# A change to a kernel

A Trainium2 kernel in Tile. Each change is traced through the code before it is run; then its result is given, and at the end why.

## The inputs

From the reference program:

~~~python
D_MODEL = 1024
BATCH = 1
SEQ = 256
DEPTH = 1
GRID_W = 64
CTX_LEN = 256
HEAD_DIM = 64
ROPE_THETA = 10000.0
NORM_EPS = 1e-6
F32 = jnp.float32
A_HEADS = 4
A_QK = HEAD_DIM
A_V = 2 * HEAD_DIM
A_QBLOCK = 128
B_HEADS = 4
B_DK = HEAD_DIM // 2
B_DV = HEAD_DIM
B_GATE_RANK = 16
B_GATE_TAU = 16.0
B_CHUNK = 64
C_HEADS = 4
C_DH = HEAD_DIM
NA_ROWS = 8
NA_COLS = 16
A_WIDTH = A_HEADS * A_V
B_WIDTH = B_HEADS * B_DV
C_WIDTH = C_HEADS * C_DH
MIX_WIDTH = A_WIDTH + B_WIDTH + C_WIDTH
IN_SIZES = (A_HEADS * 2 * A_QK, A_HEADS * 2 * A_QK, A_WIDTH,
            B_HEADS * B_DK, B_HEADS * B_DK, B_WIDTH, B_WIDTH, 2 * B_GATE_RANK,
            C_WIDTH, C_WIDTH, C_WIDTH)
IN_WIDTH = sum(IN_SIZES)
N_GROUPS = 4
EXPERTS_PER_GROUP = 8
N_EXPERTS = N_GROUPS * EXPERTS_PER_GROUP
TOP_K = 2
EXPERT_HIDDEN = 512
MOE_BLOCK = 128
DEPTH_2 = 2
CHUNK = 64
Q_BLOCK = 128
EPS = 1e-6
A_HEADS_2 = 8
A_NOPE = 64
A_ROPE = 32
A_VDIM = 64
A_QLORA = 256
A_KVLORA = 128
B_DIM = 64
POOL_CH = 64
def setup_inputs(seed=0):
    out = dict(first_inputs(seed))
    for name, value in second_inputs(seed + 1).items():
        if name != "x":
            out[name + "_2"] = value
    return out
def setup_inputs(seed=0):
    import zlib
    import numpy as np
    out = dict(_drawn_inputs(seed))
    spreads = {}
    factors = {'diff_sub_g': 3.909,
     'gla_b_decay': 3.305,
     'gla_norm_g': 5.83,
     'na_rel_bias': 50.343,
     'b_router_group': 7.248,
     'b_router_expert': 3.128,
     'q_norm_g_2': 3.09,
     'kv_norm_g_2': 3.105,
     'b_group_2': 8.0,
     'b_expert_2': 2.843,
     'final_g_2': 21.352,
     'pool_scale_2': 3.116}
    for name, (base, spread) in spreads.items():
        noise = np.random.default_rng([zlib.crc32(name.encode()), seed]).standard_normal(out[name].shape)
        drawn = base * np.exp(spread * noise) if base else spread * noise
        out[name] = jnp.asarray(drawn.astype(out[name].dtype))
    for name, factor in factors.items():
        out[name] = (out[name] * factor).astype(out[name].dtype)
    return out
~~~

## The kernel

This version passes the check below. Parts that the changes do not touch are left out, as marked.

~~~python
import math
from contextlib import ExitStack
import numpy as np
import concourse.bass as bass
import concourse.tile as tile
from concourse import mybir
from concourse._compat import with_exitstack
F32 = mybir.dt.float32
F32R = mybir.dt.float32r
I32 = mybir.dt.int32
AF = mybir.ActivationFunctionType
OP = mybir.AluOpType
# ... lines 13 to 23 left out
SEQ_A = "A k0 B s0 s1 C k1 t0 D i0 E t1 F i1 t2 G p0 H t3 p1"
# ... lines 25 to 30 left out
class Block:
    def __init__(self, kind, first, n, at=0, spare=False):
        self.kind, self.first, self.n, self.at, self.spare = kind, first, n, at, spare
        self.width = 128 // n
def _plan(start, statics, wide, early, wides, pairs, late):
    lead = statics // wide
# ... lines 37 to 39 left out
    blocks = [Block("static", start + wide * i, wide) for i in range(lead)] + quads[:early]
    for r, halves in enumerate(wides):
        blocks += [Block("rank", r, 1, 128 * i) for i in range(halves)]
    blocks += [Block("rank", len(wides) + 2 * i, 2) for i in range(pairs)] + quads[early:]
    main = len(blocks)
    blocks += [Block("rank", len(cap) + 2 * i, 2, spare=True) for i in range(SPARE // 2)]
    return start, statics, lead, blocks, main, len(cap), cap
PLAN = {1: _plan(8, 4, 2, 3, (2, 1), 2, 2), 2: _plan(8, 8, 4, 0, (), 4, 4)}
# ... lines 48 to 56 left out
def _consts_main():
    i_ = np.arange(128)
    ident = np.eye(128)
# ... lines 60 to 70 left out
    for k in (1, 2):
        st0, ns, lead, _, _, nr, cap = PLAN[k]
# ... lines 73 to 75 left out
        pad[:32, 24 + k] = 128 // (ns // lead) * static
        pad[:32, 72 + 32 * k:72 + 32 * k + nr] = np.array(cap)[None, :]
    return np.concatenate([ident, strict, iota1, rev8, pad], 1).astype(np.float32)
CM = {"ident": (0, 128), "strict": (128, 256), "iota1": (256, 512), "rev8": (512, 520), "key1": (520, 521),
# ... lines 80 to 82 left out
N_CM = 712
# ... lines 84 to 94 left out
    same = (u // 64) == (s // 64)
# ... lines 96 to 123 left out
    st = np.concatenate([s0, s1], 1)
# ... lines 125 to 135 left out
C2 = {"cos": (0, 256), "sin": (256, 512), "mla": (512, 896), "st": (896, 1280), "neg": (1280, 1664),
      "tri": (1664, 1792), "band": (1792, 1792 + 4 * 384)}
VEC = {}
def _vec_slots():
# ... lines 140 to 146 stand in the diff
N_VEC = _vec_slots()
def layout(inputs):
    g = {k: np.asarray(v) for k, v in inputs.items()}
    a = {}
    a["x"] = g["x"].reshape(256, 1024)
    a["ctx"] = g["ctx"].reshape(2, 128, 1024).transpose(1, 0, 2).reshape(128, 2048)
    wm = g["w_mod"][0]
    a["wmod"] = wm[:, 2048:].reshape(8, 128, 2, 2048).transpose(2, 0, 1, 3)
    a["wmod0"] = wm[:, :2048].reshape(8, 128, 2, 8, 128).transpose(3, 1, 0, 2, 4)
    bg = np.zeros((128, 2, 512), np.float32)
    bm = g["b_mod"][0].reshape(3, 4, 512)[1:]
    for i in range(4):
        bg[32 * i:32 * i + 2] = bm[None, :, i]
    a["bg"] = bg.reshape(128, 1024)
# ... lines 161 to 166 left out
    a["win"] = np.stack([w[:, order[n]].reshape(8, 128, 256).transpose(1, 0, 2) for n in WIN_BLOCKS])
# ... lines 168 to 170 left out
    a["wgb"] = wg.reshape(8, 128, 64).transpose(1, 0, 2)
# ... lines 172 to 174 left out
        wd[32 * d + 16] = g["gla_b_decay"][0, d]
    a["wdec"] = wd
    a["wout"] = g["w_out"][0].reshape(2, 4, 128, 2, 512).transpose(3, 0, 2, 1, 4).reshape(4, 128, 4, 512)
    a["up1"] = g["w_expert_up"][0].reshape(32, 4, 2, 128, 1024).transpose(0, 1, 3, 2, 4)
# ... lines 179 to 185 stand in the diff
        wr.append(np.concatenate([g["w_group_2"][l], g["w_expert_2"][l]], 1))
        br.append(np.concatenate([g["b_group_2"][l], g["b_expert_2"][l]]))
    wr = [r.reshape(8, 128, 36).transpose(1, 0, 2).reshape(128, 288) for r in wr]
    a["wr1"] = wr[0]
    win2, wuq2, wsm2 = [], [], []
    for l in range(2):
        w = g["w_in_2"][l]
        kr = np.tile(np.arange(384, 416), 4)
        blocks = [np.arange(0, 256), np.concatenate([np.arange(256, 384), kr])]
        blocks += [np.arange(416 + 256 * i, 416 + 256 * (i + 1)) for i in range(4)]
        win2.append(np.stack([w[:, b].reshape(8, 128, 256).transpose(1, 0, 2) for b in blocks]))
        uq = g["w_uq_2"][l].reshape(256, 8, 96)
        nope = uq[:, :, :64].reshape(256, 512)
# ... lines 199 to 201 left out
        wuq2.append(np.concatenate([nope, rope.reshape(256, 256)], 1).reshape(2, 128, 768).transpose(1, 0, 2))
        ukv = g["w_ukv_2"][l].reshape(128, 8, 128)
# ... lines 204 to 206 left out
        pw = pw.reshape(2, 128, 128).transpose(1, 0, 2).reshape(128, 256)
        wsm2.append(np.concatenate([ukv[:, :, :64].reshape(128, 512), ukv[:, :, 64:].reshape(128, 512), pw,
                                    wr[1 + l]], 1))
    a["win2"], a["wuq2"], a["wsm2"] = np.stack(win2), np.stack(wuq2), np.stack(wsm2)
    a["wout2"] = g["w_out_2"].reshape(2, 2, 4, 128, 2, 512).transpose(0, 4, 1, 3, 2, 5).reshape(2, 4, 128, 4, 512)
    v = np.zeros((128, N_VEC), np.float32)
    def put(name, arr):
        o0, o1 = VEC[name]
        v[:arr.shape[0], o0:o1] = arr
    def col(vec):
        return vec.reshape(-1, 128).T
# ... lines 218 to 223 stand in the diff
    put("ggla", np.tile(g["gla_norm_g"][0], 2)[:, None])
    one = np.zeros((128, 1), np.float32)
    one[16] = one[48] = 1.0
    put("one", one)
    a["br"] = np.stack(br).reshape(1, 108)
    for l in range(2):
        put(f"n1g{l}", col(g["norm1_g_2"][l]))
        put(f"n2g{l}", col(g["norm2_g_2"][l]))
        put(f"qg{l}", col(g["q_norm_g_2"][l]))
        put(f"kvg{l}", col(g["kv_norm_g_2"][l]))
# ... lines 234 to 240 stand in the diff
    dc = np.clip(c[None, :] - c[:, None], -15, 15) + 15
    st = np.clip(c - 8, 0, 48)
    ok = (c[None, :] >= st[:, None]) & (c[None, :] < st[:, None] + 16)
    idx = np.where(ok, dr * 31 + dc, 15 * 31)
    rp = np.concatenate([g["na_rel_bias"][0].reshape(4, 15 * 31), np.full((4, 1), NEG, np.float32)], 1)
    a["bias"] = rp[:, idx].reshape(4, 2, 128, 256).transpose(2, 0, 1, 3)
    a["cm"], a["c1"], a["c2"] = _consts_main(), _consts_first(), _consts_second()
# ... lines 248 to 250 left out
class Stream:
    def __init__(self, nc, pool, slots, queue=None):
        self.nc, self.pool, self.free = nc, pool, list(slots)
        self.queue = queue or nc.sync
        self.specs, self.ready = [], []
        self.want, self.held = 0, []
        self.kinds = {}
    def unit(self, slot, dt=F32):
        u = Unit()
        u.slot = slot
        if self.kinds.get(slot, (None,))[0] != dt:
# ... lines 262 to 264 left out
    def add(self, src, dst=None):
        self.specs.append((src, dst))
    def pump(self):
        while self.specs:
            src, dst = self.specs[0]
            if dst is not None:
                self.queue.dma_start(dst, src)
                self.specs.pop(0)
                continue
            if not self.free:
                return
            if callable(src):
# ... lines 277 to 288 stand in the diff
    def reserve(self, n):
        self.want += n
    def borrow(self, dt=F32):
        return self.unit(self.held.pop(0), dt)
    def release(self, *units):
        for u in units:
            if self.want:
                self.want -= 1
                self.held.append(u.slot)
            else:
                self.free.append(u.slot)
        self.pump()
class K:
    pass
def _flat1(ap):
    n = len(ap.shape)
    ap = ap.rearrange("e p a b -> (e p) a b") if n == 4 else ap.rearrange("e p a -> (e p) a")
    return _flat(ap)
def _flat(ap):
    n = len(ap.shape)
# ... lines 309 to 313 left out
def hybrid_kernel(ctx: ExitStack, tc: tile.TileContext, A, out, dbg=None):
    nc = tc.nc
    pe, act, dve, pool = nc.tensor, nc.scalar, nc.vector, nc.gpsimd
    cons = ctx.enter_context(tc.tile_pool(name="cons", bufs=1))
    ringp = ctx.enter_context(tc.tile_pool(name="ringp", bufs=1))
    ctx.enter_context(tc.manual_schedule())
    def dump(name, ap):
        if dbg is not None and name in dbg:
            nc.gpsimd.dma_start(dbg[name], ap)
    def mark(label):
        if dbg is not None and "_mark" in dbg:
            dbg["_mark"](label)
    S = Stream(nc, ringp, range(RING - LENT - 1))
    lent = [S.unit(RING - LENT + i, F32R if i < 8 else F32) for i in range(LENT)]
    X = Unit()
    def take_x(u):
        X.u, X.t = u, u.t.rearrange("p (a d) -> p a d", a=2)
    take_x(S.unit(RING - LENT - 1))
    vecs = cons.tile([128, N_VEC], F32, name="vecs")
    cm = cons.tile([128, N_CM], F32, name="cm")
    S.add(A["vecs"], vecs)
    S.add(A["x"].rearrange("(a p) d -> p a d", p=128), X.t)
    S.add(A["cm"], cm)
    S.add(A["ctx"])
    S.add(_flat(A["wmod0"][0]))
    def stream_first(wgb, small):
        S.add(_flat(A["win"][0]))
        S.add(_flat(A["wgb"]), wgb)
        for u in range(1, 8):
            S.add(_flat(A["wmod0"][u]))
        for src, dst in small:
            S.add(src, dst)
        S.add(A["c1"])
        for b in range(1, 12):
            S.add(_flat(A["win"][b]))
            if 2 <= b < 10:
                S.add(A["wmod"][0, b - 2])
            if b == 9:
                S.add(A["bg"])
        S.add(_flat(A["bias"]))
        for u in range(8):
            S.add(A["wmod"][1, u])
        for u in range(4):
            S.add(_flat(A["wout"][u]))
    routes = {}
    def expert(R, u):
# ... lines 360 to 365 stand in the diff
        rank = blk.first + i
        def get():
            if key not in routes:
                return None
            R = routes[key]
            ap = _flat1(src[bass.ds(expert(R, rank), 1)][(slice(None),) + sub])
            if rank < 2:
                return ap
            if "n" not in R.regs:
                nr = PLAN[key[0]][5]
                R.regs["n"] = nc.values_load(R.info[0:1, nr + SPARE + 1:nr + SPARE + 2], engines=[ENG.SP], min_val=0,
                                             max_val=32)
            return ap, R.regs["n"] > rank
        return get
    def add_moe(key, ups, dns, nu, nd):
        _, _, lead, blocks, NL, _, _ = PLAN[key[0]]
# ... lines 382 to 400 stand in the diff
                if b == 0:
                    S.add(A["c2"][:, 0:1792])
                if b == 1:
                    S.add(_flat(A["wuq2"][l]))
                    S.add(A["wsm2"][l])
            S.add(A["c2"][:, 1792:])
# ... lines 407 to 413 stand in the diff
        return cm[:, CM[n][0]:CM[n][1]]
    ident = cmc("ident")
    ones = cons.tile([128, 128], F32, name="ones")
    dve.memset(ones, 1.0)
# ... lines 418 to 432 left out
    def inv_root(wk, v, n, tag, tiles=None):
# ... lines 434 to 451 left out
    def transpose_cols(ps, src, dst, scale, bias, off):
        for dp in range(4):
            pt = bank(ps)
            for i in range(2):
                for a in range(2):
                    pe.transpose(pt[:, i * 256 + a * 128:i * 256 + (a + 1) * 128],
                                 src[:, a, (2 * dp + i) * 128:(2 * dp + i + 1) * 128], ident)
            for i in range(2):
# ... lines 460 to 462 left out
                if i == 0:
                    if bias is None:
                        act.activation(o, s, AF.Copy, scale=scale[:, dt:dt + 1])
                    else:
                        act.activation(o, s, AF.Identity, scale=scale[:, dt:dt + 1], bias=bias[:, dt:dt + 1])
                elif bias is None:
                    dve.tensor_scalar(o, s, scale[:, dt:dt + 1], None, op0=OP.mult)
                else:
                    dve.tensor_scalar(o, s, scale[:, dt:dt + 1], bias[:, dt:dt + 1], op0=OP.mult, op1=OP.add)
# ... lines 472 to 478 left out
    def blk(t, a, hf):
        return t[:, a, hf * 512:(hf + 1) * 512]
    def inv_rms(wk, ss, n, shape, tag):
        r = wk.tile(shape, F32, name="rs" + tag)
        act.activation(r, ss, AF.Ln, scale=1.0 / n, bias=epst)
# ... lines 484 to 495 left out
    def out_begin(ps, mixT, order):
        O = K()
        O.mixT, O.order, O.n = mixT, order, 0
        O.us = [S.take() for _ in range(4)]
# ... lines 500 to 510 left out
    def out_route(kind, O, E, finish, wr, brow, xT, tmp, spent):
        ss = cons.tile([128, 6], F32, name="ss")
        def finished(po, a, sl, j):
            finish(a, sl, po)
            act.activation(po, X.t[:, a, sl], AF.Square, scale=1.0 / 32, accum_out=ss[:, j:j + 1])
# ... lines 516 to 520 left out
        R.nh = 2 if kind == 1 else 1
        ps = R.es.enter_context(tc.tile_pool(name="psM" + E.name, bufs=1, space=PSUM))
        R.hu, R.lu = S.borrow(F32R), S.borrow(F32R)
# ... lines 524 to 529 left out
        R.mm = lambda: tag("mm", bufs=4 - R.nh)
        R.up = lambda: tag("up", R.nh * 512)
        R.y = [None] * 4
        def start_y(j):
            R.y[j] = bank(E.ps, "po" if j < 2 else "tr")
            pe.matmul(R.y[j], lhsT=ident, rhs=X.t[:, j // 2, j % 2 * 512:j % 2 * 512 + 512], start=True, stop=False,
                      skip_group_check=True)
        def group(a, c0, n, j):
            po = R.mm()[:, 0:n]
# ... lines 539 to 541 left out
        def trans(a, k0, n, on_act):
            pt = bank(E.ps, "tr")
            for j in range(n):
                k = k0 + j
                pe.transpose(pt[:, j * 128:(j + 1) * 128], X.t[:, a, k * 128:(k + 1) * 128], ident)
# ... lines 547 to 572 left out
        def choose(a):
# ... lines 574 to 581 left out
            rev8 = cmc("rev8").rearrange("p (g e) -> p g e", g=1).to_broadcast(s8)
            rev4 = cmc("rev8")[:, 0:4]
            dve.reduce_max(gm, lg, axis=AX.X)
            dve.reduce_max(m1, le, axis=AX.X)
            dve.scalar_tensor_tensor(ogf, lg, gm, rev4, op0=OP.is_equal, op1=OP.mult)
            dve.tensor_tensor(o1, le, m1.to_broadcast(s8), op=OP.is_equal)
            dve.reduce_max(gb, ogf, axis=AX.X)
            dve.tensor_mul(o1, o1, rev8)
            dve.tensor_scalar(ogf, ogf, gb, None, op0=OP.is_equal)
            dve.reduce_max(mb, o1, axis=AX.X)
            dve.tensor_mul(rg, rev8, og.to_broadcast(s8))
            dve.tensor_tensor(o1, o1, mb.to_broadcast(s8), op=OP.is_equal)
# ... lines 594 to 668 left out
    def first_phase():
        with ExitStack() as es:
            wk = es.enter_context(tc.tile_pool(name="wkA", bufs=1))
# ... lines 672 to 679 left out
            lam = spareq[:, 256:384].rearrange("p (a b) -> p a b", a=2)
# ... lines 681 to 694 left out
            blocks = []
# ... lines 696 to 725 left out
            xn = b1.t.rearrange("p (a d) -> p a d", a=2)
# ... lines 727 to 765 left out
            def h_piece(dt):
                hf = wh.tile([128, 512], F32, name="hf", bufs=2)
                for i in range(2):
                    sl = slice(i * 256, (i + 1) * 256)
                    act.activation(hf[:, sl], xrs[dt // 4][:, dt % 4, sl], AF.Identity, scale=G1[:, dt, i:i + 1],
                                   bias=modT[:, 0, dt, i:i + 1])
# ... lines 772 to 987 left out
            st, kj, at = [None, None], {}, {}
# ... lines 989 to 1080 left out
            bias = Unit()
# ... lines 1082 to 1257 left out
    def moe_phase(kind, l, R, final=None):
        _, _, lead, blocks, NL, NR, _ = PLAN[kind]
        NS = NR + SPARE
        hid = 512 if kind == 1 else 256
        nf = hid // 128
        uw = 2 * hid
        nh = uw // 512
        key = (kind, l)
        with ExitStack() as es:
            wx = es.enter_context(tc.tile_pool(name=f"wkX{kind}{l}", bufs=1))
            wk = es.enter_context(tc.tile_pool(name=f"wkM{kind}{l}", bufs=1))
            es.callback(R.es.close)
            mm, y = R.mm, R.y
            mark("route")
            scale = G2 if kind == 1 else vec(f"n2g{l}")
            bias = None
            if kind == 1:
                bias = wx.tile([128, 8], F32, name="bias2")
# ... lines 1276 to 1286 left out
            def sel_p(g):
                P = wk.tile([128, 2, 256], F32R, name="P")
                i = 2 * g
                while i < min(2 * g + 2, len(blocks)):
                    blk, m = blocks[i], 1
                    if i == 2 * g and i + 1 < len(blocks) and blk.at == 0:
                        nxt = blocks[i + 1]
                        if (nxt.kind, nxt.n, nxt.at, nxt.first) == (blk.kind, blk.n, 0, blk.first + blk.n):
                            m = 2
                    n, w, c = m * blk.n, blk.width, (i - 2 * g) * 128
                    sh = [128, n, w]
                    io = iota[:, blk.at:blk.at + w].rearrange("p (o r) -> p o r", o=1).to_broadcast(sh)
                    tab = rpm if blk.kind == "static" else R.rp
                    for a in range(2):
                        src = tab[:, a, blk.first:blk.first + n]
                        dve.tensor_tensor(P[:, a, c:c + n * w].rearrange("p (e r) -> p e r", e=n), io,
                                          src.rearrange("p (e o) -> p e o", o=1).to_broadcast(sh), op=OP.is_equal)
# ... lines 1304 to 1306 left out
            def sel_g(g):
                P = grp[g][0].bitcast(F32)
                p = mm()
                pair = blocks[2 * g:2 * g + 2]
                for b, blk in enumerate(pair):
                    tab, w = (R.Gf if blk.kind == "static" else R.G), blk.width
                    for e in range(blk.n):
                        o = p[w * e:w * e + w, 2 * b:2 * b + 2]
                        c = 128 * b + w * e
                        for a in range(2):
                            pe.matmul(o, lhsT=P[:, a, c:c + w], rhs=tab[:, a, blk.first + e], start=(a == 0),
                                      stop=(a == 1))
                nb = len(pair)
# ... lines 1320 to 1322 left out
            def gather(g, dp):
                P, _, xg = grp[g]
                p = mm()
# ... lines 1326 to 1334 left out
                for i in range(2):
                    dt = 2 * dp + i
                    o = p[:, i * 256:(i + 1) * 256]
                    s, b = scale[:, dt:dt + 1], (bias[:, dt:dt + 1] if kind == 1 else 0.0)
                    if i == 0:
                        act.activation(xg[:, dt], o, AF.Identity if kind == 1 else AF.Copy, scale=s, bias=b)
                    elif kind == 1:
# ... lines 1342 to 1356 left out
            dve.tensor_scalar(key1, cn, 32.0, cmc(f"key{kind}")[0:32], op0=OP.mult, op1=OP.subtract)
            dve.tensor_scalar(kd, ident[0:32, 0:32], key1, None, op0=OP.mult)
            def rank_experts():
                p = mm()
# ... lines 1361 to 1365 left out
                dve.reduce_sum(rank, cmp, axis=AX.X)
                dve.tensor_scalar(ind[:, 0:NR], cmc("dyn")[0:32, 0:NR], rank, None, op0=OP.is_equal)
                dve.tensor_mul(caps, ind[:, 0:NR], cmc(f"cap{kind}")[0:32, 0:NR])
                dve.reduce_sum(capv, caps, axis=AX.X)
                dve.tensor_add(capv, capv, cmc(f"off{kind}")[0:32])
                dve.tensor_scalar(th, cmc(f"thr{kind}")[0:32], capv, cn, op0=OP.add, op1=OP.is_lt)
                dve.reduce_sum(nu[:, 0:1], th, axis=AX.X)
                dve.tensor_scalar(nu[:, 1:2], key1, 0.5, None, op0=OP.is_gt)
            def place_units():
                pu = mm()
                pe.matmul(pu[0:32, 0:1], lhsT=strict[0:32, 0:32], rhs=nu[:, 0:1], start=True, stop=True)
                pe.matmul(pu[0:1, 4:6], lhsT=ones[0:32, 0:1], rhs=nu, start=True, stop=True)
                for a in range(2):
                    pe.transpose(pu[0:32, 128 + a * 128:256 + a * 128], rpm[:, a], ident)
# ... lines 1380 to 1383 left out
                R.rT = wk.tile([32, 256], F32, name="yh")
# ... lines 1385 to 1393 left out
            def gates():
                dg = wx.tile(s4, F32, name="dg")
                dve.tensor_sub(dg, lg, gm.to_broadcast(s4))
# ... lines 1397 to 1401 left out
                dve.reduce_sum(pg.rearrange("p a x o -> p a (x o)"), dg.rearrange("p a g o -> p a (g o)"), axis=AX.X)
                w1 = wx.tile(s4, F32, name="w1")
                dve.tensor_scalar(w1, e2, 1.0, None, op0=OP.add)
                dve.tensor_mul(w1, w1, pg.to_broadcast(s4))
# ... lines 1406 to 1408 left out
                dve.tensor_mul(o1, o1, w1.to_broadcast(s8))
                dve.tensor_mul(o2, o2, e2.to_broadcast(s8))
# ... lines 1411 to 1415 left out
                dve.tensor_copy(R.Gf[:, :, :, 0], cmc("tok").rearrange("p (a o) -> p a o", o=1).to_broadcast([128, 2, 32]))
            def publish():
                pq = mm()
# ... lines 1419 to 1421 left out
                routes[key] = R
                S.pump()
            def tables():
                pq = mm()
                for a in range(2):
# ... lines 1427 to 1430 left out
                    pe.transpose(pq[0:32, 256 + a * 128:384 + a * 128], R.Gd[:, a], ident)
# ... lines 1432 to 1435 left out
            def unit_gates():
                pw = mm()
# ... lines 1438 to 1442 left out
                dve.tensor_copy(R.G[:, :, :, 0], cmc("tok").rearrange("p (a o) -> p a o", o=1).to_broadcast([128, 2, NS]))
            st = {}
            per = 2 if kind == 1 else 4
            def shared(p):
                return p < len(blocks) and blocks[p].at > 0
            class Ring:
# ... lines 1449 to 1451 left out
                def units(self, p, tag, n):
                    if shared(p):
                        return self.kept.pop(tag)
                    if (p, tag) == (lead - 1, "down") and self.S is S:
                        return self.kept.pop("ahead")
                    us = [self.S.take() for _ in range(n)]
                    if (p, tag) == (lead - 2, "down") and self.S is S:
                        self.kept["ahead"] = [self.S.take() for _ in range(n)]
# ... lines 1460 to 1462 left out
                def done(self, p, us):
                    if not shared(p + 1):
                        self.S.release(*us)
                def up(self, p, dt, hf):
                    if dt % per == 0 and hf == 0:
                        self.us = self.units(p, ("up", dt), blocks[p].n)
                    return [u.t.rearrange("p (k c) -> p k c", k=per)[:, dt % per, hf * 512:(hf + 1) * 512]
                            for u in self.us]
                def up_done(self, p, dt):
                    if dt % per == per - 1:
                        self.done(p, self.us)
                def down(self, p, f, hf):
# ... lines 1475 to 1480 stand in the diff
                    self.done(p, self.ds)
            def reload(p, slots):
                sub = Stream(nc, ringp, slots, pool)
                sub.kinds = S.kinds
                first = blocks[p].first
                es = [nc.values_load(R.info[0:1, u:u + 1], engines=[ENG.Pool], min_val=0, max_val=31)
                      for u in (first, first + 1)]
                ups, dns = (A["up1"], A["dn1"]) if kind == 1 else (A["gu2"][l], A["dn2"][l])
                for src, n in ((ups, 8 // per), (dns, nf // 2)):
                    for i in range(n):
                        for e in es:
                            sub.add(_flat1(src[bass.ds(e, 1)][:, i]))
                sub.pump()
                return Ring(sub)
            def pair_mm(out, x_of, ws, start, stop):
                w = 128 // len(ws)
                for e, wt in enumerate(ws):
                    pe.matmul(out[w * e:w * e + w], lhsT=x_of(w * e, w * e + w), rhs=wt, start=start, stop=stop)
            def up(p, src, hooks=()):
# ... lines 1500 to 1503 left out
                for h in hooks.get(-1, ()):
                    h()
                for dt in range(8):
                    for hf in range(nh):
                        pair_mm(pu[:, hf * 512:(hf + 1) * 512], lambda a, b: xg[:, dt, c + a:c + b], src.up(p, dt, hf),
                                dt == 0, dt == 7)
                    src.up_done(p, dt)
                    for h in hooks.get(dt, ()):
# ... lines 1512 to 1517 left out
            def tr(p):
                s = st[p]
                pt = mm()
                for f in range(nf):
                    pe.transpose(pt[:, f * 128:(f + 1) * 128], s.hd[:, f * 128:(f + 1) * 128], ident)
                s.hT = wk.tile([128, nf, 128], F32, name="hdT")
                act.activation(s.hT.rearrange("p f s -> p (f s)"), pt[:, 0:hid], AF.Copy)
# ... lines 1525 to 1527 left out
            def split_y(p, hf, pd):
                s = st[p]
                end = p == NL - 1 and hf == 1
                yh = wk.tile([128, 512], F32R, name="P" if end else "yh")
                yl = wk.tile([128, 512], F32R, name="xg" if end else "yl")
                if kind == 1:
                    dve.scalar_tensor_tensor(pd, pd, s.gt, gmod[:, hf * 512:(hf + 1) * 512], op0=OP.mult, op1=OP.mult)
                    act.activation(yh, pd, AF.Copy)
                    dve.tensor_sub(yl, pd, yh.bitcast(F32))
                else:
                    act.activation(yh, pd, AF.Copy, scale=s.gt)
                    dve.scalar_tensor_tensor(yl, pd, s.gt, yh.bitcast(F32), op0=OP.mult, op1=OP.subtract)
                s.y[hf] = (yh, yl)
            def down(p, src):
                s = st[p]
                s.y, pds = {}, {}
                last = p == NL - 1
                m = 2 if last else nf
                for z in range(0, nf, m):
                    for hf in range(2):
                        if z == 0:
                            pds[hf] = mm()
                        for f in range(z, z + m):
                            pair_mm(pds[hf], lambda a, b: s.hT[:, f, a:b], src.down(p, f, hf), f == 0, f == nf - 1)
                            if hf == 1 and f == (nf - 1 if last else nf // 2):
                                scat(p, ALL[0:2])
# ... lines 1554 to 1559 stand in the diff
                    for i in range(2):
                        pe.matmul(y[2 * a + hf], lhsT=s.sm[:, a * 128:(a + 1) * 128], rhs=s.y[hf][i], start=False,
                                  stop=True, skip_group_check=True)
            def spare(p, nun):
                if p == len(blocks):
                    return
                with tc.If(nun > 2 * (p - NL)):
# ... lines 1567 to 1570 left out
                    hT = area[:, 1024:1024 + hid].rearrange("p (f s) -> p f s", f=nf)
# ... lines 1572 to 1576 left out
                    pg = mm()
                    c0 = 128 * b
                    for e in range(2):
                        for a in range(2):
                            c = c0 + 64 * e
                            pe.matmul(pg[64 * e:64 * e + 64, 0:2], lhsT=P.bitcast(F32)[:, a, c:c + 64],
                                      rhs=R.G[:, a, blocks[p].first + e], start=(a == 0), stop=(a == 1))
# ... lines 1584 to 1588 left out
                    for dt in range(8):
                        for hf in range(nh):
                            pair_mm(pu[:, hf * 512:(hf + 1) * 512], lambda u, v: xg[:, dt, c0 + u:c0 + v],
# ... lines 1592 to 1595 left out
                    pt = mm()
                    for f in range(nf):
                        pe.transpose(pt[:, f * 128:(f + 1) * 128], hd[:, f * 128:(f + 1) * 128], ident)
                    act.activation(hT.rearrange("p f s -> p (f s)"), pt[:, 0:hid], AF.Copy)
                    for hf in range(2):
                        pd = mm()
                        for f in range(nf):
                            pair_mm(pd, lambda u, v: hT[:, f, u:v], src.down(p, f, hf), f == 0, f == nf - 1)
                        if kind == 1:
                            dve.scalar_tensor_tensor(yt, pd, gt[:, 1:2], gmod[:, hf * 512:(hf + 1) * 512],
                                                     op0=OP.mult, op1=OP.mult)
                        else:
                            dve.tensor_scalar(yt, pd, gt[:, 1:2], None, op0=OP.mult)
                        for a in range(2):
                            pe.matmul(y[2 * a + hf], lhsT=smw[:, a * 128:(a + 1) * 128], rhs=yt, start=False,
                                      stop=True, skip_group_check=True)
# ... lines 1612 to 1617 stand in the diff
                               3: [gates, first[3]], 5: [tables], 7: [unit_gates]}
            else:
                first_hooks = {-1: [first[0], rank_experts, first[1]], 1: [place_units], 3: [publish, first[2]],
                               4: [gates, first[3]], 6: [tables], 7: [unit_gates]}
            ring_src = Ring(S)
            ng = (NL + 1) // 2
            ALL = [(0, 0), (1, 0), (0, 1), (1, 1)]
            for p in range(NL + 1):
                g = p // 2
                if p == NL - 2:
# ... lines 1628 to 1634 stand in the diff
                    break
                if p > 0 and p % 2 == 0 and g + 1 < ng:
                    sel_p(g + 1)
                if p == 0:
                    up(p, ring_src, first_hooks)
                    sel_p(1)
                    sel_g(0)
                else:
                    up(p, ring_src)
                for z in range(2):
# ... lines 1645 to 1665 stand in the diff
            junk = {}
            def square(a, i, hf, on_act):
                x, o = y[2 * a + hf] if i == 0 else blk(X.t, a, hf), ss[:, a, i, hf:hf + 1]
                if on_act not in junk:
                    junk[on_act] = mm()
                if on_act:
                    act.activation(junk[on_act], x, AF.Square, scale=1.0 / 32, accum_out=o)
# ... lines 1673 to 1678 stand in the diff
                    dve.tensor_mul(blk(X.t, a, hf), y[2 * a + hf], fgu.t[:, hf * 512:(hf + 1) * 512])
            square(0, 0, 0, True)
            keep(1, 0)
            square(1, 0, 0, True)
# ... lines 1683 to 1691 left out
                square(1, 1, 1, False)
            dve.scalar_tensor_tensor(v[:, :, 0:1], ss[:, :, 0, 0:1], EPS, ss[:, :, 0, 1:2], op0=OP.add, op1=OP.add)
            if nv == 2:
                dve.tensor_add(v[:, :, 1:2], ss[:, :, 1, 0:1], ss[:, :, 1, 1:2])
# ... lines 1696 to 1703 stand in the diff
            if final == 1:
                xn = R.lu.t.rearrange("p (a d) -> p a d", a=2)
                for a, hf in ((0, 0), (0, 1), (1, 0), (1, 1)):
# ... lines 1707 to 1714 stand in the diff
        with ExitStack() as es:
            wk = es.enter_context(tc.tile_pool(name=f"wkB{l}", bufs=1))
            E = banks(f"B{l}")
            ps = E.ps
# ... lines 1719 to 1723 left out
            hl = S.borrow(F32R)
            sets = [[S.borrow(F32R) for _ in range(2)] for _ in range(2)]
            hT = [u.t.rearrange("p (k t) -> p k t", k=8) for u in (hu, hl)]
            ready = []
            def prep():
# ... lines 1729 to 1732 left out
                u = S.take()
                hi, lo = (v.t for v in sets[n % 2])
                halves = [slice(q * 1024, (q + 1) * 1024) for q in range(2)]
                for sl in halves:
                    act.activation(hi[:, sl], u.t[:, sl], AF.Copy)
                def low():
                    for sl in halves:
                        dve.tensor_sub(lo[:, sl], u.t[:, sl], hi[:, sl])
                    S.release(u)
# ... lines 1742 to 1746 left out
            S.reserve(5)
            low = prep()
            c2u = S.take()
            for a in range(2):
                dve.tensor_scalar(dg[:, a], ident, R.vrt[a][-1], None, op0=OP.mult)
            g1 = vec(f"n1g{l}")
            for dp in range(4):
                pt = bank(ps)
                for i in range(2):
                    for a in range(2):
                        pe.matmul(pt[:, i * 256 + a * 128:i * 256 + (a + 1) * 128],
                                  lhsT=X.t[:, a, (2 * dp + i) * 128:(2 * dp + i + 1) * 128], rhs=dg[:, a], start=True,
                                  stop=True)
                dts = [(dt, pt[:, i * 256:(i + 1) * 256]) for i, dt in enumerate((2 * dp, 2 * dp + 1))]
                for dt, v in dts:
                    act.activation(hT[0][:, dt], v, AF.Copy, scale=g1[:, dt:dt + 1])
                for dt, v in dts:
                    dve.scalar_tensor_tensor(hT[1][:, dt], v, g1[:, dt:dt + 1], hT[0][:, dt], op0=OP.mult,
                                             op1=OP.subtract)
            low()
            if l == 0:
                for a in range(2):
                    pool.tensor_scalar(X.t[:, a], X.t[:, a], R.vrt[a][0], None, op0=OP.mult)
            mark("inprojB")
            def block():
# ... lines 1772 to 1774 left out
                if prep.n == 2:
                    hold.uq, hold.usm = S.take(), S.take()
                return w
            def proj_d():
                w = block()
                p = bank(ps)
                for i, (pw, ph) in enumerate(TERMS):
                    for f in range(2):
                        for dt in range(8):
                            pe.matmul(p[:, f * 256:(f + 1) * 256], lhsT=w[pw][:, dt, f * 128:(f + 1) * 128],
                                      rhs=hT[ph][:, dt], start=(i == 0 and f == 0 and dt == 0),
                                      stop=(i == 2 and dt == 7), skip_group_check=True)
                return p
            def proj_t(st, a):
                if a == 0:
                    st.w, st.p = block(), bank(ps)
                for dt in range(8):
                    mm3(st.p[:, a * 256:(a + 1) * 256], lambda z: st.w[z][:, dt],
                        lambda z: hT[z][:, dt, a * 128:(a + 1) * 128], dt == 0, dt == 7, flip=True)
# ... lines 1794 to 1801 left out
            xu = S.borrow()
# ... lines 1803 to 1805 left out
            ku = S.borrow()
# ... lines 1807 to 1812 left out
            au = S.borrow()
# ... lines 1814 to 1819 left out
            for i in range(2):
                dve.scalar_tensor_tensor(cq[:, i], pcq[:, i * 256:(i + 1) * 256], vec(f"qg{l}")[:, i:i + 1], rq,
                                         op0=OP.mult, op1=OP.mult)
            dve.scalar_tensor_tensor(ckv, pkv[:, 0:256], vec(f"kvg{l}"), rk, op0=OP.mult, op1=OP.mult)
            cosv, sinv = c2c("cos"), c2c("sin")
            def rope(src, n):
                sw = swt
                dve.stream_shuffle(sw[:, 0:n], src, SWAP)
                cb = cosv.rearrange("p (o t) -> p o t", o=1).to_broadcast([128, n, 256])
                sb = sinv.rearrange("p (o t) -> p o t", o=1).to_broadcast([128, n, 256])
# ... lines 1830 to 1833 left out
            dve.tensor_add(kT[64:96, 0:4], krw[64:96].to_broadcast([32, 4, 256]), sw[64:96, 0:1].to_broadcast([32, 4, 256]))
# ... lines 1835 to 1869 left out
            g2 = vec(f"n2g{l}").rearrange("p (k o) -> p k o", o=1).to_broadcast([128, 8, 36])
# ... lines 1871 to 1873 left out
            S.release(uq)
            bu = S.borrow()
# ... lines 1876 to 1881 left out
            S.release(usm, xu)
            mla = c2c("mla")
            mu = S.borrow()
            mixT = mu.t.rearrange("p (a t) -> p a t", a=8)
            mark("mla")
            def pv(h, slot, vals, pT, odd_done):
# ... lines 1888 to 1892 left out
                pair = ((0, hold.pT), (1, pT))
                for m, v in pair:
# ... lines 1895 to 1897 left out
                for m, v in pair:
# ... lines 1899 to 1902 left out
            def mla_item(h):
# ... lines 1904 to 1909 left out
                def soft():
# ... lines 1911 to 1914 left out
                    for i, sl in enumerate((slice(0, 256), slice(256, 384))):
                        dve.reduce_max(nm[:, i:i + 1], e[:, sl], axis=AX.X, negate=True)
                        act.activation(e[:, sl], e[:, sl], AF.Exp, bias=nm[:, i:i + 1], accum_out=sm[:, i:i + 1])
# ... lines 1918 to 1922 left out
                def fin():
                    p = bank(ps, "tr")
                    for i, c in enumerate((256, 0, 128)):
                        pe.transpose(p[:, i * 128:(i + 1) * 128], t.e[:, c:c + 128], ident)
# ... lines 1927 to 1931 left out
            def stick_item(h):
# ... lines 1933 to 1943 left out
                def soft():
# ... lines 1945 to 1950 left out
                    act.activation(sp, sp, AF.Ln, bias=1.0)
# ... lines 1952 to 1967 left out
            def pool_part(gp):
# ... lines 1969 to 1976 left out
                def second():
                    p = bank(ps, "tr")
                    pe.matmul(p[:, 0:256], lhsT=wsm[:, gp * 128:(gp + 1) * 128], rhs=dT, start=True, stop=True)
                    act.activation(mixT[:, 6 + gp], p[:, 0:256], AF.Copy, scale=vec(f"ps{l}")[:, gp:gp + 1])
# ... lines 1981 to 1985 left out
            def do_u(a):
                p = proj_t(ust, a)
                dve.tensor_copy(ut[:, a], p[:, a * 256:(a + 1) * 256])
                if a == 1:
                    bandu.u = S.take()
                    S.release(hu, hl, *sets[0], *sets[1])
# ... lines 1992 to 2002 left out
            S.reserve(2)
            S.release(ku, c2u, bandu.u, au, bu)
            mark("outprojB")
            dump(f"mixT2{l}", mixT)
            def finish(a, sl, po):
                dve.tensor_add(X.t[:, a, sl], X.t[:, a, sl], po)
            return out_route(2, hold.O, E, finish, wrk, brow[:, 1 + l], lu.t, lu.t, ([mu], [lu]))
    R = first_phase()
    R = moe_phase(1, 0, R, 0)
    for l in range(2):
# ... lines 2013 to 2019 stand in the diff
    from concourse.bass_utils import run_bass_kernel_spmd as _run
    a = layout(inputs)
    nc = _bacc.Bacc("TRN2", target_bir_lowering=False, num_devices=1, dynamic_dma_scratch_size=SCRATCH)
    arrays, args = {}, {}
    for name in _NAMES:
        arrays[f"in_{name}_dram"] = a[name]
        args[name] = nc.dram_tensor(f"in_{name}_dram", a[name].shape, F32, kind="ExternalInput").ap()
    o = nc.dram_tensor("out_0_dram", (256, 1024), F32, kind="ExternalOutput").ap()
# ... lines 2028 to 2030 left out
    return r.results[0]["out_0_dram"].reshape(1, 256, 1024)
~~~

## The check

Each version is built for the chip and then run in the instruction-level simulator with its race detector on. The run must end, and the outputs must be finite and agree with the reference within bounds. A version can fail by a data race, a semaphore race, a deadlock, NaN or inf, wrong values, a read of memory that it has not written, or a refusal by the build. The simulator fills memory that was never written with NaN and refuses most reads of bytes that still belong to an earlier tile. Tile gives a tile its slot at its first write; tiles of one tag take their slots in the order in which the code first writes them, while other ready work may be reordered; a deadlock over slots is found when the kernel is built. The race detector takes semaphore waits and drains, with what follows from them, as order. Queue order serves between TensorE's matmuls and transposes, except in the row-tile case below; on another engine it does not order a compute instruction's write after an earlier compute instruction's read, whatever the distance. It also counts as data races, when nothing orders them, two engines on one PSUM bank and 32-partition quadrant, reads included; two matmuls from different row tiles of one tiling mode into one bank and quadrant; and two Pool instructions in which different Q7 cores both read or both write the same 16 partitions, the cores being counted from each operand's start partition. A wait on an engine's compute instruction covers its earlier compute instructions. Most reads of SBUF or PSUM bytes last written under another tensor's name are refused, padding included.

## Change 1, to the kernel above

~~~diff
--- before.py
+++ after.py
@@ -140,7 +140,7 @@
     o = 0
     for n, s in [("c", 16), ("bmod", 48), ("g1", 8), ("g2", 8), ("gsub", 1), ("ggla", 1), ("one", 1),
                  ("n1g0", 8), ("n1g1", 8), ("n2g0", 8), ("n2g1", 8), ("qg0", 2), ("qg1", 2), ("kvg0", 1),
-                 ("kvg1", 1), ("ps0", 2), ("ps1", 2)]:
+                 ("kvg1", 1), ("ps0", 2), ("ps1", 2), ("fg0", 8), ("fg1", 8)]:
         VEC[n] = (o, o + s)
         o += s
     return o
@@ -179,7 +179,7 @@
     a["dn1"] = g["w_expert_down"][0].reshape(32, 2, 2, 128, 1024).transpose(0, 1, 3, 2, 4)
     gu = np.concatenate([g["w_gate_2"].reshape(2, 32, 1024, 256), g["w_up_2"].reshape(2, 32, 1024, 256)], 3)
     a["gu2"] = gu.reshape(2, 32, 2, 4, 128, 512).transpose(0, 1, 2, 4, 3, 5)
-    a["dn2"] = g["w_down_2"].reshape(2, 32, 2, 128, 1024).transpose(0, 1, 3, 2, 4)[:, :, None]
+    a["dn2"] = g["w_down_2"].reshape(2, 32, 2, 128, 2, 512).transpose(0, 1, 3, 4, 2, 5).reshape(2, 32, 1, 128, 2, 1024)
     wr = [np.concatenate([g["w_router_group"][0], g["w_router_expert"][0]], 1)]
     br = [np.concatenate([g["b_router_group"][0], g["b_router_expert"][0]])]
     for l in range(2):
@@ -218,6 +218,8 @@
     cc = np.stack([g["c"].reshape(8, 128), g["c_ctx"].reshape(8, 128)], -1)
     put("c", cc.transpose(1, 0, 2).reshape(128, 16))
     put("bmod", col(g["b_mod"][0]))
+    put("fg0", col(g["final_g"]))
+    put("fg1", col(g["final_g_2"]))
     put("g1", col(g["norm1_g"][0]))
     put("g2", col(g["norm2_g"][0]))
     put("gsub", col(g["diff_sub_g"][0]))
@@ -234,7 +236,6 @@
         put(f"ps{l}", col(g["pool_scale_2"][l]))
     a["vecs"] = v
     a["lam"] = g["diff_lambda"][0].reshape(1, 256)
-    a["fg"] = np.stack([g["final_g"], g["final_g_2"]])[:, None, :]
     t = np.arange(256)
     r, c = t // 64, t % 64
     dr = r[None, :] - r[:, None] + 7
@@ -277,12 +278,14 @@
                 src = src()
                 if src is None:
                     return
-            cond = None
-            if isinstance(src, tuple):
-                src, cond = src
             self.specs.pop(0)
             u = self.unit(self.free.pop(0))
-            self.queue.dma_start(u.t[:, :src.shape[1]], src, **({} if cond is None else {"cond": cond}))
+            at = 0
+            for part in src if isinstance(src, list) else [src]:
+                ap, cond = part if isinstance(part, tuple) else (part, None)
+                w = ap.shape[1]
+                self.queue.dma_start(u.t[:, at:at + w], ap, **({} if cond is None else {"cond": cond}))
+                at += w
             self.ready.append(u)
     def take(self):
         return self.ready.pop(0)
@@ -360,6 +363,15 @@
         if u not in R.regs:
             R.regs[u] = nc.values_load(R.info[0:1, u:u + 1], engines=[ENG.SP], min_val=0, max_val=31)
         return R.regs[u]
+    def halves(key, src, blk, i, half):
+        pair = [piece(key, src, blk, i + j, (0,)) for j in range(2)]
+        def get():
+            got = [p() for p in pair]
+            if got[0] is None:
+                return None
+            got = [v if isinstance(v, tuple) else (v, None) for v in got]
+            return [(ap[:, 1024 * half:1024 * half + 1024], cond) for ap, cond in got]
+        return get
     def piece(key, src, blk, i, sub):
         if blk.kind == "static":
             return _flat(src[blk.first + i][sub])
@@ -382,19 +394,26 @@
         def add(p, src, n):
             if blocks[p].at:
                 return
+            if key[0] == 2 and p == NL - 1 and src is dns:
+                for hf in range(2):
+                    for e in (0, 2):
+                        S.add(halves(key, src, blocks[p], e, hf))
+                return
             for i in range(n):
                 for e in range(blocks[p].n):
                     S.add(piece(key, src, blocks[p], e, (i,)))
         for p in range(NL + 1):
+            ahead = key[0] == 2 and p == NL - 1
+            if ahead:
+                add(p - 1, dns, nd)
             if p < NL:
                 add(p, ups, nu)
-            if p > 0 and p != lead:
+            if p > 0 and p != lead and not ahead:
                 add(p - 1, dns, nd)
             if p == lead - 1:
                 add(p, dns, nd)
     def stream_rest():
         add_moe((1, 0), A["up1"], A["dn1"], 4, 2)
-        S.add(A["fg"][0].to_broadcast([128, 1024]))
         for l in range(2):
             for b in range(6):
                 S.add(_flat(A["win2"][l, b]))
@@ -407,7 +426,6 @@
             for u in range(4):
                 S.add(_flat(A["wout2"][l, u]))
             add_moe((2, l), A["gu2"][l], A["dn2"][l], 2, 1)
-        S.add(A["fg"][1].to_broadcast([128, 1024]))
     def vec(n):
         return vecs[:, VEC[n][0]:VEC[n][1]]
     def cmc(n):
@@ -1475,6 +1493,11 @@
                     n = blocks[p].n
                     if f == 0 and hf == 0:
                         self.ds = self.units(p, "down", n * (nf // 2))
+                    if kind == 2 and p == NL - 1:
+                        return [self.ds[2 * hf + e // 2].t.rearrange("p (e f c) -> p e f c", e=2, f=2)[:, e % 2, f]
+                                for e in range(4)]
+                    if kind == 2:
+                        return [u.t.rearrange("p (h f c) -> p h f c", h=2, f=2)[:, hf, f] for u in self.ds]
                     return [u.t.rearrange("p (k c) -> p k c", k=2)[:, f % 2, hf * 512:(hf + 1) * 512]
                             for u in self.ds[f // 2 * n:f // 2 * n + n]]
                 def down_done(self, p):
@@ -1554,6 +1577,16 @@
                         if z + m == nf:
                             split_y(p, hf, pds[hf])
                 src.down_done(p)
+            def down_half(p, src, hf):
+                s = st[p]
+                if hf == 0:
+                    s.y = {}
+                pd = mm()
+                for f in range(nf):
+                    pair_mm(pd, lambda a, b: s.hT[:, f, a:b], src.down(p, f, hf), f == 0, f == nf - 1)
+                split_y(p, hf, pd)
+                if hf == 1:
+                    src.down_done(p)
             def scat(p, blocks):
                 s = st[p]
                 for a, hf in blocks:
@@ -1612,6 +1645,19 @@
                     src.down_done(p)
                     act.preload_act_table_set("natural_log_exp_and_others")
                     spare(p + 1, nun)
+            fgs = {}
+            def final_row():
+                if final is None:
+                    return
+                fgs[0] = S.borrow()
+                col = vec(f"fg{final}")
+                for hf in range(2):
+                    pf = mm()
+                    for k in range(4):
+                        pe.matmul(pf[:, k * 128:(k + 1) * 128],
+                                  lhsT=col[:, 4 * hf + k:4 * hf + k + 1].to_broadcast([128, 128]), rhs=ident, start=True,
+                                  stop=True)
+                    act.activation(fgs[0].t[:, hf * 512:(hf + 1) * 512], pf, AF.Copy)
             first = [lambda dp=dp: gather(0, dp) for dp in range(4)]
             if kind == 1:
                 first_hooks = {-1: [first[0], rank_experts, first[1]], 0: [place_units], 1: [publish, first[2]],
@@ -1628,7 +1674,15 @@
                     nun = nc.values_load(R.info[0:1, NS:NS + 1], engines=[ENG.PE, ENG.Activation, ENG.DVE, ENG.Pool],
                                          min_val=0, max_val=SPARE)
                 if p == NL - 1:
-                    S.reserve(5 if final == 1 else 6)
+                    S.reserve({0: 7, 1: 6}.get(final, 6))
+                    if kind == 2:
+                        scat(p - 2, ALL[2:])
+                        down(p - 1, ring_src)
+                if p == NL and kind == 2:
+                    down_half(p - 1, ring_src, 0)
+                    down_half(p - 1, ring_src, 1)
+                    scat(p - 1, ALL[0:2])
+                    break
                 if p == NL:
                     scat(p - 2, ALL[2:])
                     down(p - 1, ring_src)
@@ -1645,21 +1699,23 @@
                     if p % 2 == 1 and g + 1 < ng:
                         for dp in (2 * z, 2 * z + 1):
                             gather(g + 1, dp)
-                    if p >= 2 and z == 0:
+                    if p >= 2 and z == 0 and not (kind == 2 and p == NL - 1):
                         scat(p - 2, ALL[2:])
                 if p % 2 == 1 and g + 1 < ng:
                     sel_g(g + 1)
                 if p == NL - 1:
                     act.preload_act_table_set("natural_log_exp_and_others")
                     spare(NL, nun)
-                if p > 0:
+                    final_row()
+                if p > 0 and not (kind == 2 and p == NL - 1):
                     down(p - 1, ring_src)
                 tr(p)
+                if kind == 2 and p == NL - 1:
+                    scat(p - 1, ALL[2:])
             scat(NL - 1, ALL[2:])
             mark("moe_end")
             take_x(S.borrow())
-            if final is not None:
-                fgu = S.take()
+            fgu = fgs.get(0)
             nv = 2 if final == 0 else 1
             ss = wx.tile([128, 2, nv, 2], F32, name="ssf")
             v, r, t = (cons.tile([128, 2, nv], F32, name=f"f{c}{nv}") for c in "vrt")
@@ -1673,6 +1729,8 @@
                 else:
                     dve.scalar_tensor_tensor(junk[on_act], x, 1.0 / 1024, x, op0=OP.mult, op1=OP.mult, accum_out=o)
             def keep(a, hf):
+                if final == 1 and hf == 1:
+                    return
                 if final is None:
                     dve.tensor_copy(blk(X.t, a, hf), y[2 * a + hf])
                 else:
@@ -1696,8 +1754,6 @@
                 dve.scalar_tensor_tensor(v[:, :, 1:2], v[:, :, 0:1], EPS, v[:, :, 1:2], op0=OP.mult, op1=OP.add)
             inv_root(wx, v, 2 * nv, "", (r, t))
             vrt = [[r[:, a, i:i + 1] for i in range(nv)] for a in range(2)]
-            if final is not None:
-                S.release(fgu)
             mark("final")
             R.lu = S.unit(R.lu.slot)
             R.vrt = vrt
@@ -1707,8 +1763,11 @@
                     if hf == 0:
                         act.activation(blk(xn, a, hf), blk(X.t, a, hf), AF.Copy, scale=vrt[a][0])
                     else:
-                        dve.tensor_scalar(blk(xn, a, hf), blk(X.t, a, hf), vrt[a][0], None, op0=OP.mult)
+                        dve.scalar_tensor_tensor(blk(xn, a, hf), y[2 * a + hf], vrt[a][0], fgu.t[:, 512:1024], op0=OP.mult,
+                                                 op1=OP.mult)
                         nc.sync.dma_start(out[a * 128:(a + 1) * 128], xn[:, a])
+            if final is not None:
+                S.release(fgu)
             return R
     def second_phase(l, R):
         hu, lu = R.hu, R.lu
@@ -2013,7 +2072,7 @@
         R = second_phase(l, R)
         R = moe_phase(2, l, R, 1 if l == 1 else None)
 _NAMES = ["x", "ctx", "wmod", "wmod0", "win", "wgb", "wdec", "wout", "up1", "dn1", "gu2", "dn2", "wr1", "br", "win2", "wuq2", "wsm2",
-          "wout2", "vecs", "lam", "bg", "fg", "bias", "cm", "c1", "c2"]
+          "wout2", "vecs", "lam", "bg", "bias", "cm", "c1", "c2"]
 def kernel(**inputs):
     import concourse.bacc as _bacc
     import concourse.tile as _tile
~~~

### Trace

1. Hunks in order.
- `_vec_slots`: 16 columns, `fg0` and `fg1`.
- `dn2` reordered; `put("fg0")` and `put("fg1")` added; `a["fg"]` removed.
- `pump`: a source may be a list of parts, packed into one unit.
- `halves`: two experts' half-matrices in one unit.
- `add_moe`: for kind 2, downs of NL-2 precede ups of NL-1; last downs go by halves. Both `fg` stream entries go.
- `Ring.down`: new views for kind 2.
- `down_half`; `final_row` (tag `mm`, one borrowed unit).
- Reserve counts 6/5 become 7/6/6; reordered `scat` and `down` at p = NL-1 and NL.
- `fgu` from `fgs`; `keep` skips hf 1 for final 1; last output scaled from PSUM; `S.release(fgu)` later; `_NAMES` loses `fg`.

2. Layout of `dn2`. `reshape(2,32,2,128,2,512)` is (l, e, f, p, hf, c). `transpose(0,1,3,4,2,5)` gives (l, e, p, hf, f, c), so a flattened row is hf*1024 + f*512 + c. `halves` slices `1024*half : 1024*half+1024`, which is one hf with both f. The ordinary view `"p (h f c)"` with `[:, hf, f]` picks the same bytes. The last block's `"p (e f c)"` with `[:, e % 2, f]` reads expert e % 2 at offset 1024*(e%2) + 512*f, matching `at` = 0 then 1024.

3. Unit order for the last block. Adds: (hf0,e0), (hf0,e2), (hf1,e0), (hf1,e2). Reads: `self.ds[2*hf + e//2]`, so hf 1, e 3 gives ds[3], experts 2 and 3. `units` takes n*(nf//2) = 4*1 = 4. This rests on the last block having n = 4; the `quads` construction is left out, while `quads[early:]` with early 0 ends the list. A spare block has n = 2 and takes the ordinary view; `reload` loads whole rows. Consistent.

4. Do stream order and take order agree? For kind 2 the adds run ..., up(NL-2), down(NL-3), down(NL-2), up(NL-1), down(NL-1). `ahead` blocks the second add of down(NL-2), and p = NL adds down(NL-1). The loop takes up(NL-2), down(NL-3), then at p = NL-1 down(NL-2), up(NL-1), then at NL `down_half`. They match. `src is dns` compares the same object passed through.

5. `pump` with lists. Unpublished route: `got[0] is None` returns None and the spec stays. Rank sources give `(ap, cond)`; plain ones are wrapped. Could a false condition leave an unwritten half? The 16 unconditional up loads of the two static blocks, with static downs, have already passed through the ring, so stale contents are finite weights. An absent expert has zero gathered rows and zero gates.

6. Reordered `scat`. At p = NL-1, `scat(NL-3, ALL[2:])` needs y[1] of NL-3, made by down(NL-3) in the trip before. `down(NL-2)` needs hT from `tr(NL-2)`, also done. Its hf 1 trip at f = 1 scatters ALL[0:2] from y[0], already split. `scat(NL-2, ALL[2:])` follows `tr(NL-1)`, before `down_half` rewrites `yh`/`yl`. Then `down_half(…,0)` writes `yh`; `down_half(…,1)` takes tags `P` and `xg`, both finished after the last `up` and spare. Final scatters: ALL[0:2] before break, ALL[2:] after. Each of the four y blocks gets each p once. `hdT` is rewritten by `tr(NL-1)` after down(NL-2) has read it. The lines making `s.sm` are left out, but its life, through `tr` of the next block, is what the old loop had.

7. PSUM in `down_half`. `pair_mm` with four experts writes partitions 32e..32e+31, each its own quadrant, start at f = 0 and stop at f = 1. K is 128, so there are no row tiles. By the Trainium skill's PSUM page a start clears only the bank and quadrants it writes, so the four chains do not disturb one another.

8. `final_row`. lhsT is column `4*hf+k` broadcast to [128,128], rhs is the identity: out[m,n] = g[(4hf+k)*128+n] for every m. `col` makes exactly those columns. Four starts in one bank: each slice is one closed matmul, and clearing bits leaves data, so earlier slices survive. Operands are SBUF fp32, 512 output columns, one bank. In kind 1 `mm` has two buffers, and no open `mm` tile crosses the call, as `pds` belongs to the later down. ScalarE reads PSUM and writes SBUF fp32, legal.

9. Is a unit held when `final_row` borrows? Reserve precedes `up(NL-1)`, and in kind 2 also `down(NL-2)`; their releases (at least 8 from the up) fill 7 or 6. The call comes after `spare`, so any held slots spare uses are still there. Counts: final 0, 7-1-1 = 5, matching `hl` plus four `sets`; final None, 6-1 = 5; final 1 borrows only fgu and X.

10. Can seven held units starve kind 1's last downs? RING is left out. A lower bound: second_phase may hold hu, lu, hl, four sets, X (8), five reserved, c2u, uq, usm, and one incoming, 17. Minus hu and lu, the ring has about 15; minus 7 leaves 8, what a quad's downs (4*2) take. Before, fg occupied one more unit afterwards, so totals agree. Kind 2 needs 4 beside 6. The margin looks thin, but the printed lines show no shortage.

11. Final code. For final 1, `keep` skips hf 1 of X.t. Readers: the hf 0 branch reads hf 0; the hf 1 branch reads `y[2*a+hf]`, `vrt`, `fgu.t[:, 512:1024]`. `square` with i = 1 reads X.t; nv is 1 there, though its guard is partly left out. VectorE has one PSUM tensor input, legal. y stays open until `R.es.close`, at the end of the `with`. For final 0, both halves of X.t are written with fg. Release now follows the last fgu read; for final 0 want is 0, so the slot goes to `free` and is refilled, Tile ordering that DMA after the reads.

12. Remaining places: `vecs` grows 64 bytes per partition; no printed line reads `A["fg"]` any more; `R.nh` is untouched.

13. Weighing: no step ended in a fault. The riskiest access is the last block's packed down read, closed by `self.ds[2 * hf + e // 2]` against the order in `add`. Residual risk lies in ring capacity with seven reserved and in the unseen spare lines. The forecast is a pass.

Verdict before the run: it passes the check (chance of passing: 82 in 100).

### Result

The version passed the check. It also gave the right result on a Trainium2 chip.

## Why change 1 passed

A near version deadlocked:

~~~text
DeadlockException: Deadlock detected!
Tile yh_7880 (needed by I-7882, InstActivation from kernel.py::1561) is waiting for a slot of tag 'yh' (without tag= or offset=, a tile's tag is its name) of pool 'wkM20' (bufs=1); all of that tag's slots are held by yh_7856.
If the tiles on a line above must be live at the same time, raise bufs= for their tag or give some of them another tag.
  line 2086, in kernel: with _tile.TileContext(nc) as tc:
~~~

From that version to this one:

~~~diff
--- before.py
+++ after.py
@@ -1677,4 +1677,5 @@
                     S.reserve({0: 7, 1: 6}.get(final, 6))
                     if kind == 2:
+                        scat(p - 2, ALL[2:])
                         down(p - 1, ring_src)
                 if p == NL and kind == 2:
@@ -1699,5 +1700,5 @@
                         for dp in (2 * z, 2 * z + 1):
                             gather(g + 1, dp)
-                    if p >= 2 and z == 0:
+                    if p >= 2 and z == 0 and not (kind == 2 and p == NL - 1):
                         scat(p - 2, ALL[2:])
                 if p % 2 == 1 and g + 1 < ng:
~~~

The tightest place is the moved last-but-one down of kind 2. Pool `wkM20` gives tag `yh` one slot (`bufs=1` in the message). After `down(NL-3)`, that slot holds the hf 1 result, which `scat(NL-3, ALL[2:])` still has to read, since `ALL[2:]` is (0,1) and (1,1). With nf = 2, `down(NL-2)` reaches `split_y` for hf 0 in its first round and asks for a new `yh`.

The passing version writes `scat(p - 2, ALL[2:])` directly before `down(p - 1, ring_src)` at p = NL-1, so the old tile's last reader comes first. The guard `not (kind == 2 and p == NL - 1)` keeps the later call from adding that block twice.

The near version left the scatter after `up(NL-1)`, behind the moved down. Its message names `yh_7880`, needed by an InstActivation and waiting on `yh_7856`. These are the tile written by `act.activation(yh, pd, AF.Copy, scale=s.gt)` in `down(NL-2)` for hf 0 and the hf 1 tile of NL-3: the lines that differ move only the NL-3 scatter, and that alone ends the deadlock. The write waits for a reader that the code places after it.

The deciding fact, that tag `yh` has one slot and an earlier `yh` tile still holds it, is in the message. The build stopped there, so that version gave no program for a chip.

The trace in hindsight. Step 6 decided it: it orders the scatter of NL-3 before `down(NL-2)`. It justifies that only by data being ready ("made by down(NL-3) in the trip before"). It names the rewriting of `yh`/`yl` for the next pair but not for this one, so the slot risk was half closed. Steps 3, 9 and 10 rested on left-out lines: the quad construction, the spare and reload slots, and RING. Step 10's 17 adds up as 8 + 5 + 3 + 1, but is an estimate. The pass settles, for this build, that ring capacity with seven reserved suffices and that the last block's packed order is right.

To carry over. When a change moves a producer earlier under a tag with one slot in a `manual_schedule` region, check that no reader of the tag's previous tile is written, on its engine, behind an instruction that waits for the producer's first write, and that a moved reader is removed from its old place.
